# A change to a kernel

A Trainium2 kernel in raw Bass. Each change is traced through the code before it is run; then its result is given, and at the end why.

## The inputs

From the reference program:

~~~python
D_MODEL = 1024
BATCH = 1
SEQ = 1024
DEPTH = 1
DEC_BATCH = 1
DEC_SEQ = 64
PAST_LEN = 512
CHUNK = 64
CONV_W = 4
D_RNN = 1024
RG_BLOCKS = 8
RG_BW = D_RNN // RG_BLOCKS
RG_C = 8.0
D_ML = 2 * D_MODEL
H_ML = 8
DH_IN = D_ML // H_ML
DK = 128
DV = 256
D_FF = 4 * D_MODEL
EPS = 1e-6
IN_SIZES = (D_RNN, D_RNN, D_ML, D_ML, H_ML, H_ML, D_MODEL, D_MODEL)
D_IN_TOTAL = 2 * D_RNN + 2 * D_ML + 2 * H_ML + 2 * D_MODEL
kernel_name = 'hawk_mlstm_parallel_streaming_step'
~~~

The reference program's inputs, by name, type and shape:

~~~text
x_prompt: float32 [1, 1024, 1024]
x_sample: float32 [1, 64, 1024]
state_rglru_conv: float32 [1, 1, 3, 1024]
state_rglru_h: float32 [1, 1, 1024]
state_mlstm_conv: float32 [1, 1, 3, 2048]
state_mlstm_C: float32 [1, 1, 8, 256, 128]
state_mlstm_n: float32 [1, 1, 8, 128]
state_mlstm_m: float32 [1, 1, 8]
norm_mix: float32 [1, 1024]
w_in: float32 [1, 1024, 8208]
b_if: float32 [1, 16]
conv_rglru_w: float32 [1, 4, 1024]
conv_rglru_b: float32 [1, 1024]
rglru_wa: float32 [1, 8, 128, 128]
rglru_ba: float32 [1, 1024]
rglru_wx: float32 [1, 8, 128, 128]
rglru_bx: float32 [1, 1024]
rglru_lambda: float32 [1, 1024]
conv_mlstm_w: float32 [1, 4, 2048]
conv_mlstm_b: float32 [1, 2048]
mlstm_wq: float32 [1, 8, 256, 128]
mlstm_wk: float32 [1, 8, 256, 128]
mlstm_wv: float32 [1, 8, 256, 256]
w_branch_a: float32 [1, 1024, 1024]
w_branch_b: float32 [1, 2048, 1024]
w_out: float32 [1, 1024, 1024]
norm_mlp: float32 [1, 1024]
w_mlp_up: float32 [1, 1024, 4096]
w_mlp_down: float32 [1, 4096, 1024]
norm_final: float32 [1024]
~~~

## The kernel

This version passes the check below. Parts that the changes do not touch are left out, as marked.

~~~python
from contextlib import ExitStack
import numpy as np
import concourse.bass as bass
from concourse import mybir
F32 = mybir.dt.float32
F32R = mybir.dt.float32r
ACT = mybir.ActivationFunctionType
ALU = mybir.AluOpType
P = 128
D_MODEL = 1024
SEQ = 1024
DEC_SEQ = 64
# ... lines 13 to 22 left out
KB = D_MODEL // P
# ... lines 24 to 37 left out
CHUNK = 512
# ... lines 39 to 49 left out
W_GB = W_HEAD + PER_HEAD * LAST_HEAD + 2
GBS = KB - 1
W_OUT = W_GB + 2 * GBS
# ... lines 53 to 56 left out
D_PER_HEAD = 14
D_GB = D_HEAD + D_PER_HEAD * HEADS - 4
D_EARLY = D_GB
B_GROUPS = 2
B_UNITS = 4 * B_GROUPS
D_OUT = D_GB + 2 * KB
# ... lines 63 to 73 left out
A_GB, B_GB = A_HD + 4 * LAST_HEAD + 2, B_HD + 4 * LAST_HEAD + 2
A_WO, B_WO = A_GB + (GBS + 1) // 2, B_GB + GBS // 2
# ... lines 76 to 86 left out
FORMS = 7
B11, T1, T2, B21, T3, B22, T4 = range(FORMS)
P5, P6, P2, P7, P1, P3, P4 = range(1, FORMS + 1)
# ... lines 90 to 96 left out
QUARTERS = 7
# ... lines 98 to 118 left out
STORED = {B11: 0, T3: 1, B21: 2, B22: 3, T1: 4, T2: 5, T4: 6}
STORED_HI = {T1: 7, T4: 8}
KEPT = FORMS + len(SPLIT)
# ... lines 122 to 136 left out
XC, R, I, TH, G, SQ, H, GG = range(8)
IG, LF, EM, FF, MASK, MM, AR, EE = range(8)
ROWS_DVE, ROWS_ACT = 18, 7
FREE = 1
# ... lines 141 to 157 left out
def build(nc, x_t, small_d, rowmask_d, w_d, c0_d, rows_d, mixa_d, y_d, conv_d, hlast_d, c_d, n_d, m_d):
    outer = ExitStack()
    sb_in = lambda st, name, shape, dt=F32: st.enter_context(nc.sbuf_tensor(name, shape, dt))
    sb = lambda name, shape, dt=F32: sb_in(outer, name, shape, dt)
    sem = lambda name: outer.enter_context(nc.semaphore(name))
    ps = outer.enter_context(nc.psum_tensor("ps", [P, 8, BANK], F32))
    slot_a, slot_b = ps[:, 0:3, 0:TW], ps[:, 3:6, 0:TW]
    slots = [slot_a, slot_b]
    with ExitStack() as st:
        u_hi = sb_in(st, "u_hi", [P, KB, COLS], F32R)
        u_lo = sb_in(st, "u_lo", [P, KB, COLS], F32R)
    with ExitStack() as st:
        low = [[sb_in(st, f"form{f}_{part}", [P, 4, HALF], F32R) for part in ("hi", "lo")] for f in range(4)]
    with ExitStack() as st:
        last_x = sb_in(st, "last_x", [P, KB, 2, MC], F32R)
    with ExitStack() as st:
        b_low = [[sb_in(st, f"bform{f}_{part}", [P, 4, HB], F32R) for part in ("hi", "lo")] for f in range(4)]
    with ExitStack() as st:
# ... lines 176 to 178 left out
    w_raw = sb("w_raw", [P, 2, CHUNK])
    w_hi = sb("w_hi", [P, 2, CHUNK], F32R)
    w_lo = sb("w_lo", [P, 2, CHUNK], F32R)
    small = sb("small", [P, S_COLS])
# ... lines 183 to 188 stand in the diff
    hso = sb("hso", [P, KB, 2])
    nso = sb("nso", [P, HEADS, 2])
    mso = sb("mso", [HEADS, 2])
    less = sb("less", [P, KB])
    with ExitStack() as st:
        p0 = sb_in(st, "p0", [P, 4, COLS])
    with ExitStack() as st:
# ... lines 196 to 202 left out
        with ExitStack() as st2:
            rx_hi = sb_in(st2, "rx_hi", [P, COLS], F32R)
            rx_lo = sb_in(st2, "rx_lo", [P, COLS], F32R)
# ... lines 206 to 232 left out
    z_rows = acc[:, 0:2, :]
    with ExitStack() as st:
        b_high = [[sb_in(st, f"bform{f}_{part}", [P, 4, HB], F32R) for part in ("hi", "lo")] for f in range(4, 7)]
        b_rows = sb_in(st, "b_rows", [P, ROW_BUFS, COLS])
# ... lines 237 to 242 stand in the diff
        b_raw21 = sb_in(st, "b_raw21", [P, CHUNK])
# ... lines 244 to 249 stand in the diff
    with ExitStack() as st:
        act_hi = sb_in(st, "act_hi", [P, KB, COLS], F32R)
        act_lo = sb_in(st, "act_lo", [P, KB, COLS], F32R)
        tmp = sb_in(st, "tmp", [P, 4, COLS])
    with ExitStack() as st:
# ... lines 255 to 287 left out
    w_his = [w_hi[:, 0, :], w_hi[:, 1, :], hi2[:], hi3[:]]
    w_los = [w_lo[:, 0, :], w_lo[:, 1, :], lo2[:], lo3[:]]
# ... lines 290 to 292 left out
    res_t = [tmp[:, 0, 0:HALF]] * 3 + [tmp[:, 2, 0:HALF]]
    res_s = [tmp[:, 1, 0:HALF]] * 3 + [stage[:, 0, 0:HALF]]
    last_t3 = stage[:, 2, 0:HALF]
    squares = [tmp[:, 2, 0:MC]] * (KB - 1) + [stage[:, 1, 0:MC]]
# ... lines 297 to 304 stand in the diff
    kz = bc[:, 2, :]
    vt3 = vt[:].rearrange("p (c v) -> p c v", v=VW)
    conv1, conv2 = vt[:, 0:COLS], vt[:, COLS:2 * COLS]
    s_small, s_rowmask, s_raw0, s_raw1 = sem("small_in"), sem("rowmask_in"), sem("raw0_in"), sem("raw1_in")
# ... lines 309 to 311 left out
    s_chunk = sem("chunk_multiplied")
    s_drA, s_drB = sem("slot_a_drained"), sem("slot_b_drained")
    s_dr = [s_drA, s_drB]
# ... lines 315 to 318 left out
    s_sq, s_ssum, s_norm, s_std, s_rstd, s_nhi, s_nlo = [sem(n) for n in (
# ... lines 320 to 332 left out
    ao_st = [sem(f"mix_a_stored{j}") for j in range(2)]
# ... lines 334 to 346 left out
    g_sig, g_st = sem("gb_sigmoid"), sem("gb_stored")
# ... lines 348 to 355 left out
    r_raw22 = [sem(f"mlp_raw22_{j}") for j in range(2)]
    w_add, v_hi, v_lo = sem("weights_combined"), sem("weight_form_hi"), sem("weight_form_split")
    s_mm, s_snap, s_q = sem("product_done"), sem("partial_copied"), sem("quarter_out")
# ... lines 359 to 369 left out
    forms_d = nc.dram_tensor("hid_forms", (DOWN_GROUPS * KEPT, P, 4, HALF), F32, kind="Internal").ap()
# ... lines 371 to 396 left out
    def index(group, r, product):
        q = FORMS * 4 * group + FORMS * r + product
        if isinstance(group, int) and 4 * group + r == UNITS - 1 and product in (P3, P4):
            q -= 1
        return q
# ... lines 402 to 449 left out
    def last_raw_in(c):
        return [(r_raw11, 16 * UNITS + B_RAWS), (r_raw12, 16 * UNITS + B_RAWS), (r_raw21, 16 * UNITS + B_RAWS), (r_raw22[0], 8 * UNITS + B_RAWS // 2)][c % 4]
    def last_rstd(lo, hi, blocks):
        return rstd[:, lo:hi].rearrange("p (a c) -> p a c", a=1).broadcast_to([P, blocks, hi - lo])
    def b_index(t, product):
        q = FORMS * t + product
        if t == B_UNITS - 1 and product in (P3, P4):
            q -= 1
        return q
    def b_p1(t):
# ... lines 460 to 465 stand in the diff
        if k < 12:
            return b_rows[:, k % ROW_BUFS, :], h_in[k % ROW_BUFS], 16 * (k // ROW_BUFS) + 16
        return b_end_rows[:, k - 12, :], h_in[3], 64
    def loop(eng, n, body):
        with eng.Fori(0, n) as i:
            body(i)
    @block.sync
    def _(sp):
        sp.dma_start(w_raw[:, 0, :], w_d[0]).then_inc(s_raw[0], 16)
        sp.dma_start(small[:, S_GAIN:], small_d[:, S_GAIN:]).then_inc(s_x[0], 16)
        for j in range(KB):
# ... lines 477 to 479 left out
            elif j == 1:
# ... lines 481 to 487 left out
        def fetch(j, c, at):
            src = w_d[at:at + 1] if isinstance(at, int) else w_d[bass.ds(sp.snap(at), 1)]
            sp.wait_ge(s_wlo, j - 1)
            sp.dma_start(w_raw[:, c, :], src.rearrange("a p m -> p (a m)")).then_inc(s_raw[c], 16)
# ... lines 492 to 525 left out
        def raw(dst, n, inc):
            src = w_d[n:n + 1] if isinstance(n, int) else w_d[bass.ds(sp.snap(n), 1)]
            sp.dma_start(dst, src.rearrange("a p m -> p (a m)")).then_inc(inc, 16)
        def b_raw(dst, t, part, inc):
            group, r = divmod(t, 4)
            for first, end in ((0, 3), (3, 4)):
                at = D_HEAD + D_PER_HEAD * (4 * group + first) + (6 if 4 * group + first == LAST_HEAD else 10) + r
                src = w_d[at:at + D_PER_HEAD * (end - first - 1) + 1:D_PER_HEAD, :, part * P:(part + 1) * P]
                sp.dma_start(dst[:, first * P:end * P].rearrange("p (a m) -> p a m", m=P),
                             src.rearrange("a p m -> p a m")).then_inc(inc, 16)
        def b_load(f):
            sp.dma_start(b_form[f][1][:].bitcast(F32), y_forms_d[B_AT[f], :, 0:4, :]).then_inc(s_x[f + 1], 16)
        def b_row_load(k):
            dst, done, _ = b_row_buf(k)
            sp.dma_start(dst, (mixa_d if k % 2 else gbs_d)[k // 2]).then_inc(done, 16)
# ... lines 541 to 544 left out
        sp.wait_ge(s_chunk, W_GB)
# ... lines 546 to 548 left out
        b_load(T1)
        b_raw(b_raw21[:], 0, 2, r_raw21)
# ... lines 551 to 553 left out
        b_load(T2)
        gb_fetch(8, 10)
        sp.wait_ge(t_st, 16 * HEADS)
        b_raw(b_raw22[0][:], 0, 3, r_raw22[0])
# ... lines 558 to 561 left out
        sp.wait_ge(s_wlo, W_GB + 13)
        b_raw(raw11, 0, 0, r_raw11)
        sp.wait_ge(s_chunk, W_GB + 12)
        b_load(B21)
# ... lines 566 to 601 stand in the diff
        def late22_11(group, r):
            u, start = 4 * group + r, isinstance(group, int) and group == 0
            first, second = weights_at(group, r)
            if start and r == 0:
                sp.wait_ge(e_xy, 32 * 6)
                sp.wait_ge(e_zs, 32 * 3)
            else:
                sp.wait_ge(v_lo, FORMS * (u - 2) + P4 + 1 + B_PRODUCTS)
            raw(raw22s[r % 2], second + 1, r_raw22[r % 2])
            if start and r == 0:
                sp.wait_ge(s_wlo, W_MLP - 1)
            else:
                sp.wait_ge(w_add, 4 * u - 1 + B_ADDS)
            raw(raw11, first, r_raw11)
        def late21_12(group, r):
            u, start = 4 * group + r, isinstance(group, int) and group == 0
            first, second = weights_at(group, r)
            if not (start and r == 0):
                sp.wait_ge(v_lo, index(group, r, P7) - FORMS + 1 + B_PRODUCTS)
# ... lines 621 to 623 left out
            else:
                sp.wait_ge(w_add, 4 * u + B_ADDS)
# ... lines 626 to 633 left out
        def first_weights():
# ... lines 635 to 637 left out
            sp.wait_ge(s_chunk, W_MLP)
            late_forms(0)
            sp.wait_ge(w_add, 3 + B_ADDS)
# ... lines 641 to 645 left out
            sp.wait_ge(v_lo, index(0, 1, P7) - FORMS + 1 + B_PRODUCTS)
            raw(raw21, second, r_raw21)
            late_form(2, 1)
            sp.wait_ge(w_add, 4 + B_ADDS)
# ... lines 650 to 653 left out
        def up_weights(group):
            for r in range(4):
                u = 4 * group + r
                first = 32 * group + (D_MLP + 2 * r)
                sp.wait_ge(v_lo, index(group, r, P4) - 2 * FORMS + 1 + B_PRODUCTS)
                raw(raw22s[r % 2], first + 9, r_raw22[r % 2])
                sp.wait_ge(w_add, 4 * u - 1 + B_ADDS)
                raw(raw11, first, r_raw11)
                sp.wait_ge(v_lo, index(group, r, P7) - FORMS + 1 + B_PRODUCTS)
                raw(raw21, first + 8, r_raw21)
                sp.wait_ge(w_add, 4 * u + B_ADDS)
# ... lines 665 to 692 left out
        for c in range(2 * KB):
            if c < 2:
                sp.wait_ge(w_add, 4 * UNITS - 1 + c + B_ADDS)
            elif c < 4:
                sp.wait_ge(v_lo, index(ALL_GROUPS - 1, 3, P7) + 1 + B_PRODUCTS)
# ... lines 698 to 718 left out
    def _(pool):
# ... lines 720 to 723 left out
        def split(c, j, first):
            pool.wait_ge(s_raw[c], 16 * j + 16)
            if not first:
                pool.wait_ge(s_chunk, 2 * j + c - 1)
            nc.gpsimd.tensor_tensor(w_hi[:, c, :], w_raw[:, c, :], one, ALU.mult).then_inc(s_whi, 1)
# ... lines 729 to 738 left out
        pool.wait_ge(s_chunk, 2)
# ... lines 740 to 766 left out
            split(0, j + 4, False)
            split(1, j + 4, False)
        loop(pool, HEADS, head_chunks)
        for j in range(W_GB // 2 + 4, W_OUT // 2):
# ... lines 771 to 777 stand in the diff
            nc.gpsimd.tensor_tensor(out, x, y, op).then_inc(w_add, 1)
        def b_sum1(t):
            pool.wait_ge(r_raw21, 32 * t + 32)
            pool.wait_ge(r_raw22[t % 2], 32 * (t // 2) + 32)
            b_combine(b_sum[:], b_raw21[:], b_raw22[t % 2][:], ALU.add)
        def b_sum3(t):
            pool.wait_ge(r_raw11, 32 * t + 32)
            pool.wait_ge(w_add, 4 * t + 1)
            b_combine(b_raw21[:], raw11, b_raw21[:], ALU.subtract)
        def b_sum2(t):
            pool.wait_ge(v_lo, b_index(t, P5) + 1)
            b_combine(b_sum[:], b_sum[:], raw11, ALU.subtract)
        def b_sum4(t):
            pool.wait_ge(r_raw12, 32 * t + 32)
            pool.wait_ge(v_lo, b_index(t, P6) + 1)
            b_combine(b_sum[:], raw12, b_sum[:], ALU.subtract)
        def b_next(t):
            b_sum1(t)
            b_sum3(t)
            b_weight_lo(b_index(t, P5), b_sum[:])
            b_sum2(t)
            b_weight_lo(b_index(t, P6), b_sum[:])
            b_weight_lo(b_index(t, P2), raw12)
        b_weight_lo(0, raw11)
        b_next(0)
        for t in range(B_UNITS):
            final = t == B_UNITS - 1
            b_sum4(t)
            b_weight_lo(b_index(t, P7), b_raw21[:])
            if not final:
                b_weight_lo(b_p1(t + 1), raw11)
            b_weight_lo(b_index(t, P3), b_sum[:])
            b_weight_lo(b_index(t, P4), b_raw22[t % 2][:])
            if not final:
# ... lines 812 to 818 stand in the diff
            split(1, i + (W_OUT // 2 + 1), False)
        loop(pool, KB - 1, out_chunks)
        def lo(group, r, product, src):
            q, s = index(group, r, product), slot_of(group, r, product)
            pool.wait_ge(v_hi, q + 1 + B_PRODUCTS)
            nc.gpsimd.tensor_tensor(w_los[s], src, w_his[s].bitcast(F32), ALU.subtract).then_inc(v_lo, 1)
        def combine(out, a, b, op):
            nc.gpsimd.tensor_tensor(out, a, b, op).then_inc(w_add, 1)
        def sum1(group, r):
            u = 4 * group + r
            pool.wait_ge(r_raw21, 16 * u + 16 + B_RAWS)
            pool.wait_ge(r_raw22[r % 2], 32 * group + (16 * (r // 2) + 16) + B_RAWS // 2)
            combine(wsum[:], raw21, raw22s[r % 2], ALU.add)
        def sum3(group, r):
            pool.wait_ge(r_raw11, 16 * (4 * group + r) + 16 + B_RAWS)
            pool.wait_ge(w_add, 4 * (4 * group + r) + 1 + B_ADDS)
            combine(raw21, raw11, raw21, ALU.subtract)
        def sum2(group, r):
            pool.wait_ge(v_lo, index(group, r, P5) + 1 + B_PRODUCTS)
            combine(wsum[:], wsum[:], raw11, ALU.subtract)
        def sum4(group, r):
            pool.wait_ge(r_raw12, 16 * (4 * group + r) + 16 + B_RAWS)
            pool.wait_ge(v_lo, index(group, r, P6) + 1 + B_PRODUCTS)
            combine(wsum[:], raw12, wsum[:], ALU.subtract)
        def unit(group, r, final=False):
# ... lines 844 to 849 left out
            if not final:
                pool.wait_ge(v_lo, index(group, r, P3) + 1 + B_PRODUCTS)
# ... lines 852 to 859 left out
        def first_unit():
# ... lines 861 to 866 left out
            pool.wait_ge(v_lo, index(0, 0, P3) + 1 + B_PRODUCTS)
# ... lines 868 to 873 left out
        pool.wait_ge(v_hi, 1 + B_PRODUCTS)
        nc.gpsimd.tensor_tensor(w_los[0], raw11, w_his[0].bitcast(F32), ALU.subtract).then_inc(v_lo, 1)
# ... lines 876 to 878 left out
        pool.wait_ge(s_chunk, W_MLP)
# ... lines 880 to 904 left out
    def _(pe):
        def weight_block(slot, k, last_k, chunk, ws, off, last, rhs_hi, rhs_lo, before=None, done=None, parts=None):
            if chunk is not None:
                pe.wait_ge(s_wlo, chunk + 1)
            if before is not None:
                before(k)
            hi, lo = (w[:, off:off + P] for w in parts or (w_hi[:, ws, :], w_lo[:, ws, :]))
            terms = list(enumerate(((hi, rhs_hi), (hi, rhs_lo), (lo, rhs_hi))))
            order = [(n, t) for n in range(3) for t in range(TILES)]
            for n, t in order:
                w, r = terms[n][1]
                mm = nc.tensor.matmul(slots[slot][:, t, :], w, r(k)[:, t * TW:(t + 1) * TW],
                                      start=(k == 0 and n == 0), stop=(k == last_k and n == 2))
            if last:
                mm.then_inc(s_chunk, 1)
            elif k == last_k and done is not None:
                mm.then_inc(done, 1)
        def product(slot, blocks, rhs_hi, rhs_lo, before=None, done=None):
            for k, (chunk, ws, off, last) in enumerate(blocks):
                weight_block(slot, k, len(blocks) - 1, chunk, ws, off, last, rhs_hi, rhs_lo, before, done)
        def full(chunk):
            return [(chunk + k // 4 if k % 4 == 0 else None, k // 4, (k % 4) * P, k % 4 == 3) for k in range(KB)]
# ... lines 927 to 945 left out
        def first_block():
# ... lines 947 to 949 left out
            for n, (w, x) in enumerate(((hi, u_hi), (lo, u_hi), (hi, u_lo))):
                if n == 2:
                    pe.wait_ge(s_nlo, 1)
# ... lines 953 to 955 left out
        def first_xr(k):
            pe.wait_ge(s_nlo, k + 1)
# ... lines 958 to 1005 left out
        def ao(i):
            for half in range(2):
                pe.wait_ge(s_dr[half], (A_AO, B_AO)[half] + i)
                product(half, full(W_WPA + 4 * i + 2 * half), lambda k: ya_hi[:, k, :], lambda k: ya_lo[:, k, :],
                        before=lambda k: pe.wait_ge(r_ylo, k + 1 + FREE))
# ... lines 1011 to 1026 left out
        def head(h, final=False):
# ... lines 1028 to 1030 left out
            product(0, [(c0, 0, 0, False), (None, 0, P, False)], *C,
                    before=lambda k: pe.wait_ge(m_clo, 2 * h + k + 1), done=s_k_mm)
# ... lines 1033 to 1059 left out
            mm.then_inc(s_chunk, 1)
# ... lines 1061 to 1101 left out
        loop(pe, LAST_HEAD, head)
        head(LAST_HEAD, True)
        for i in range(GBS - 2):
            pe.wait_ge(s_dr[i % 2], (A_GB, B_GB)[i % 2] + i // 2)
            product(i % 2, full(W_GB + 2 * i), *U)
        for c in range(4):
            i = GBS - 2 + c % 2
            if c < 2:
                pe.wait_ge(s_dr[i % 2], (A_GB, B_GB)[i % 2] + i // 2)
            for k in range(4):
# ... lines 1112 to 1118 stand in the diff
                    pe.wait_ge(b_flo, b_lo_at(group, f, k // 2))
                w_h, w_l = (w[:, k * P:(k + 1) * P] for w in (b_his[s], b_los[s]))
                for n, (l, x) in enumerate(((w_h, b_form[f][0]), (w_h, b_form[f][1]), (w_l, b_form[f][0]))):
                    for lo, hi in HBT:
                        mm = nc.tensor.matmul(out[:, lo:hi], l, x[:, k, lo:hi],
                                              start=(k == 0 and n == 0), stop=(k == 3 and n == 2))
            mm.then_inc(s_mm, 1)
        b_multiply(0, B11, 0)
        pe.wait_ge(s_drA, A_WO)
        for t in range(B_UNITS):
            group, final = t // 4, t == B_UNITS - 1
            if t:
                pe.wait_ge(s_q, QUARTERS * t - 2)
            b_multiply(b_index(t, P5), T1, group)
            if t:
                pe.wait_ge(s_snap, t + 1)
            else:
                pe.wait_ge(s_drB, B_WO)
            b_multiply(b_index(t, P6), T2, group)
            if t:
                pe.wait_ge(s_q, QUARTERS * t - 1)
            b_multiply(b_index(t, P2), B21, group)
            if t:
                pe.wait_ge(s_q, QUARTERS * t)
            else:
                pe.wait_ge(s_snap, 1)
            b_multiply(b_index(t, P7), T3, group)
            pe.wait_ge(s_q, QUARTERS * t + 2)
            if not final:
                b_multiply(b_p1(t + 1), B11, (t + 1) // 4)
            b_multiply(b_index(t, P3), B22, group)
            pe.wait_ge(s_q, QUARTERS * t + 3)
# ... lines 1151 to 1161 stand in the diff
            for k in range(4):
                if ready is not None:
                    for made, count in ready(f, k):
                        pe.wait_ge(made, count)
# ... lines 1166 to 1170 left out
            mm.then_inc(s_mm, 1)
        def mean_square(group, r):
            b = 2 * slot_of(group, r, P4)
# ... lines 1174 to 1181 left out
        def unit(group, r, ready, ready_next, final=False):
            u = 4 * group + r
            start = isinstance(group, int) and group == 0
            if not (start and r == 0):
                pe.wait_ge(s_q, QUARTERS * u - 2 + B_QUARTERS)
            multiply(group, r, P5, ready)
            if not (start and r == 0):
                pe.wait_ge(s_snap, u + 1 + B_UNITS)
            multiply(group, r, P6, ready)
            if not (start and r == 0):
                pe.wait_ge(s_q, QUARTERS * u - 1 + B_QUARTERS)
            multiply(group, r, P2, ready)
            if start and r == 0:
                pe.wait_ge(s_snap, 1 + B_UNITS)
            else:
                pe.wait_ge(s_q, QUARTERS * u + B_QUARTERS)
            multiply(group, r, P7, ready)
            pe.wait_ge(s_q, QUARTERS * u + 2 + B_QUARTERS)
            if not final:
                multiply(group, r, P1, ready_next)
            if start and r in (1, 2):
                pe.wait_ge(s_q, QUARTERS * u + 3 + B_QUARTERS)
                mean_square(group, r)
            multiply(group, r, P3, ready)
            pe.wait_ge(s_q, QUARTERS * u + 3 + B_QUARTERS)
# ... lines 1207 to 1224 left out
        pe.wait_ge(v_lo, 1 + B_PRODUCTS)
        for k in range(4):
            pe.wait_ge(s_nlo, LO_AT[0, B11, k])
# ... lines 1228 to 1232 left out
        mm.then_inc(s_mm, 1)
# ... lines 1234 to 1254 left out
        for n in range(LAST_BANKS):
            if n % 2 == 0:
                pe.wait_ge(s_q, QUARTERS * (UNITS - 1) + (3, 5)[n // 2] + B_QUARTERS)
# ... lines 1258 to 1268 left out
        for k in range(0, KB, 2):
            pe.wait_ge(s_nlo, LO_LAST + k + 2)
# ... lines 1271 to 1294 left out
    def _(act):
        def a(out, in_, f, inc, **kw):
            nc.scalar.activation(out, in_, f, **kw).then_inc(inc, 1)
# ... lines 1298 to 1317 left out
        act.wait_ge(s_chunk, W_RG + 3)
        nc.scalar.activation(as3(rpre[:, TAIL:]), slots[RG_SLOT[0][XR]], ACT.Copy).then_inc(s_dr[RG_SLOT[0][XR]], 1)
# ... lines 1320 to 1328 left out
        def gates_out(n, half):
            wa, wx = RG_SLOT[half][WA], RG_SLOT[half][WX]
            act.wait_ge(s_r_mm, n + 1)
            nc.scalar.activation(as3(acc[:, R, :]), slots[wa], ACT.Sigmoid, bias=rp[:, 5:6]).then_inc(s_dr[wa], 1)
            act.wait_ge(s_chunk, W_RG + 7 * n + 7)
            nc.scalar.activation(as3(acc[:, I, :]), slots[wx], ACT.Sigmoid, bias=rp[:, 6:7]).then_inc(s_dr[wx], 1)
# ... lines 1335 to 1341 left out
        def rg(i, half, last):
# ... lines 1343 to 1356 left out
            if last:
                act.wait_ge(s_chunk, W_EARLY + 2)
                nc.scalar.activation(as3(rpre[:, 0:COLS]), slot_a, ACT.Copy).then_inc(s_drA, 1)
# ... lines 1360 to 1387 left out
        def ga_load(n, half):
            src = mixa_d[n:n + 1] if isinstance(n, int) else mixa_d[bass.ds(n, 1)]
            act.dma_start(ga[:, half, :], src.rearrange("a p c -> p (a c)")).then_inc(ga_in[half], 16)
        act.wait_ge(ga_st, 16 * KB)
        act.wait_ge(s_chunk, W_EARLY)
        for half in range(2):
            ga_load(half, half)
        def ao(i, half, last=False):
# ... lines 1396 to 1399 left out
            act.wait_ge(s_dr[half], (A_AO, B_AO)[half] + i + 1)
            act.dma_start(dst, ga[:, half, :]).then_inc(ao_st[half], 16)
            if not last:
                act.wait_ge(ao_st[half], 16 * i + 16)
# ... lines 1404 to 1435 left out
        def load_head(h):
            one = bass.ds(h, 1)
            src = rows_d[one].rearrange("a r c -> a (r c)")
            act.dma_start(bc[:, 0:2, :].rearrange("p r c -> p (r c)"),
                          src[:, 0:2 * COLS].broadcast_to([P, 2 * COLS])).then_inc(m_bc, 16)
            act.dma_start(csm[:, 0:DV], c0_d[one].rearrange("a p v -> p (a v)")).then_inc(m_c0, 16)
        act.wait_ge(s_chunk, W_X0 + 2)
        act.wait_ge(w_st, 48)
        for half in range(2):
            act.wait_ge(ao_st[half], 16 * KB // 2)
# ... lines 1446 to 1450 left out
        def head(h, last):
            c0 = W_HEAD + PER_HEAD * h
            em_row = rows_d[bass.ds(h, 1)].rearrange("a r c -> a (r c)")[:, 2 * COLS:]
            for cb in range(2):
                act.wait_ge(s_dr[cb], (A_HD, B_HD)[cb] + 4 * h)
                a(z_rows[:, cb, :], z_rows[:, cb, :], ACT.Sigmoid, m_zs)
            act.wait_ge(s_k_mm, h + 1)
            nc.scalar.activation(as3(kz), slot_a, ACT.Copy).then_inc(s_drA, 1)
            act.wait_ge(s_chunk, c0 + 1)
# ... lines 1460 to 1474 left out
            nc.scalar.activation(vt3[:, 0:6, 0:DV], some_v(0, 6), ACT.Copy).then_inc(s_drA, 1)
            act.wait_ge(s_va, 2 * h + 2)
            nc.scalar.activation(vt3[:, 6:7, 0:DV], some_v(3, 1), ACT.Copy).then_inc(m_vt6, 1)
            act.wait_ge(s_chunk, c0 + 2)
            nc.scalar.activation(vt3[:, 7:NCH, 0:DV], some_v(4, NCH - 7), ACT.Copy).then_inc(s_drB, 1)
# ... lines 1480 to 1506 left out
        loop(act, LAST_HEAD, lambda h: head(h, False))
        head(LAST_HEAD, True)
        def gate_store(n, row, count):
            a(acc[:, row, :], acc[:, row, :], ACT.Sigmoid, g_sig)
            act.wait_ge(g_sig, count)
            act.dma_start(gbs_d[n], acc[:, row, :]).then_inc(g_st, 16)
        def gb_out(i):
            act.wait_ge(s_dr[i % 2], (A_GB, B_GB)[i % 2] + i // 2 + 1)
            gate_store(i + 1, GB_ROW[i], i + 2)
        def b_form_hi(g, f):
            act.wait_ge(s_x[f + 1], 16 * g + 32)
            for half in range(2):
                hi, lo = (part[:, 2 * half:2 * half + 2, :] for part in b_form[f])
                a(hi, lo.bitcast(F32), ACT.Copy, b_fhi)
        def b_load(f):
            act.dma_start(b_form[f][1][:].bitcast(F32), y_forms_d[B_AT[f], :, 4:8, :]).then_inc(s_x[f + 1], 16)
# ... lines 1523 to 1529 stand in the diff
        gb_out(1)
        b_form_hi(0, B11)
        gb_out(2)
        b_form_hi(0, T1)
        gb_out(3)
        b_form_hi(0, T2)
# ... lines 1536 to 1540 left out
        act.wait_ge(w_add, 1)
        act.wait_ge(s_chunk, W_GB + 13)
        b_weight_hi(b_index(0, P5), b_sum[:])
        gb_out(5)
        b_form_hi(0, B21)
        act.wait_ge(w_add, 3)
        act.wait_ge(s_chunk, W_GB + 14)
# ... lines 1548 to 1552 left out
        def b_copy1(t):
            act.wait_ge(s_mm, b_p1(t) + 1)
            if t > 4:
                act.wait_ge(b_acc, 4 * (t - 5) + 2)
            elif t:
                act.wait_ge(s_q, QUARTERS * (t - 1) + 3)
            a(b_snap1[:], b_pairs[b_slot(b_p1(t))], ACT.Copy, s_snap)
        def mix_hi(n):
            act.wait_ge(f_row, 2 * n + 2)
            a(act_hi[:, n, :], acc[:, n, :], ACT.Copy, s_nhi)
        def b_step(t, step):
            if (t, step) == (0, 1):
                b_form_hi(0, B22)
            elif (t, step) == (0, 2):
                b_form_hi(0, T4)
            elif (t, step) == (2, 5):
                act.wait_ge(y_st, 32 * HEADS)
                act.wait_ge(t_st, 16 * HEADS)
                b_load(B11)
            elif t == 3 and step in (1, 2, 3):
                if step == 1:
# ... lines 1574 to 1597 stand in the diff
            final = t == B_UNITS - 1
            act.wait_ge(w_add, 4 * t + 2)
            b_weight_hi(b_index(t, P7), b_raw21[:])
            b_step(t, 0)
# ... lines 1602 to 1605 left out
            act.wait_ge(w_add, 4 * t + 4)
            b_weight_hi(b_index(t, P3), b_sum[:])
            b_step(t, 2)
            act.wait_ge(r_raw22[t % 2], 32 * (t // 2) + 32)
            b_weight_hi(b_index(t, P4), b_raw22[t % 2][:])
            b_step(t, 3)
            if not final:
                act.wait_ge(w_add, 4 * t + 5)
# ... lines 1614 to 1616 left out
                act.wait_ge(w_add, 4 * t + 7)
# ... lines 1618 to 1624 left out
        act.wait_ge(s_nlo, KB + KB)
        for half in range(2):
# ... lines 1627 to 1629 left out
        def w_form(group, r, product, src):
            q, s = index(group, r, product), slot_of(group, r, product)
            act.wait_ge(s_mm, q - WSLOTS + 1 + B_PRODUCTS)
# ... lines 1633 to 1637 left out
        def late_store(f, part, j, src, inc):
            act.dma_start(late_d[late_at(f, part) + j], src).then_inc(inc, 16)
        def upper(j):
            p, n = 2 * j, j
            act.wait_ge(s_dr[0], A_WO + j + 1)
# ... lines 1643 to 1652 left out
        def lower_hi(j):
            n = 4 + j
            act.wait_ge(s_dr[1], B_WO + j + 1)
# ... lines 1656 to 1658 left out
        def lower(j):
# ... lines 1660 to 1669 left out
            act.wait_ge(s_nlo, LO_AT[0, T2, j])
# ... lines 1671 to 1691 left out
        act.wait_ge(s_chunk, W_MLP - 1)
        a(w_his[0], raw11, ACT.Copy, v_hi)
        act.wait_ge(w_add, 1 + B_ADDS)
        act.wait_ge(s_chunk, W_MLP)
        a(w_his[1], wsum[:], ACT.Copy, v_hi)
        lower_hi(3)
        act.wait_ge(w_add, 3 + B_ADDS)
# ... lines 1699 to 1704 left out
        act.wait_ge(w_add, 2 + B_ADDS)
# ... lines 1706 to 1708 left out
        act.wait_ge(s_mm, 1 + B_PRODUCTS)
# ... lines 1710 to 1716 left out
        def store(group, r):
            act.wait_ge(h_step, STEPS * (4 * group + r) + STEPS)
            for src, first, n in ((hid_q[r % 2], 0, 4), (hid_t[r % 2], 4, 3), (hid_h[r % 2], 7, 2)):
                dst = forms_d[bass.ds(KEPT * group + first, n)][:, :, r, :]
                act.dma_start(dst.rearrange("f p c -> p f c"), src).then_inc(h_st[r % 2], 16)
# ... lines 1722 to 1727 left out
        def relu2(group, r, i):
            u, ap = 4 * group + r, hid_out(group, r)[(0, 3)[i]]
            act.wait_ge(s_q, QUARTERS * u + (3, 4)[i] + B_QUARTERS)
# ... lines 1731 to 1747 left out
        def load_split(v, f):
# ... lines 1749 to 1751 left out
            for part in range(2):
                src = forms_d[KEPT * (v - 1) + (STORED[f] if part else STORED_HI[f])]
                act.dma_start(form[f][part][:].bitcast(F32), src).then_inc(done, 16)
# ... lines 1755 to 1771 left out
        def last_weight(c):
            if c in (0, 1, 6):
                act.wait_ge(s_mm, index(ALL_GROUPS - 1, 3, {0: P2, 1: P7, 6: P3}[c]) + 1 + B_PRODUCTS)
            elif c == 10:
                act.wait_ge(s_mm, PRODUCTS + B_PRODUCTS)
# ... lines 1777 to 1782 left out
        def free1(group, r):
# ... lines 1784 to 1786 left out
            else:
                act.wait_ge(s_q, QUARTERS * u + 3 + B_QUARTERS)
        def unit(group, r, between=None, final=False):
            u, n = 4 * group + r, following(group, r)
            between = between if between is not None else (lambda step: None)
            act.wait_ge(w_add, 4 * u + 2 + B_ADDS)
# ... lines 1793 to 1798 left out
            act.wait_ge(w_add, 4 * u + 4 + B_ADDS)
            w_form(group, r, P3, wsum[:])
            between(2)
            act.wait_ge(r_raw22[r % 2], 32 * group + (16 * (r // 2) + 16) + B_RAWS // 2)
            w_form(group, r, P4, raw22s[r % 2])
            between(3)
            if not final:
                act.wait_ge(w_add, 4 * u + 5 + B_ADDS)
                w_form(*n, P5, wsum[:])
                between(4)
                act.wait_ge(s_mm, index(group, r, P1) + 1 + B_PRODUCTS)
                free1(group, r)
                copy1(u + 1, bank(group, r, P1))
                act.wait_ge(w_add, 4 * u + 7 + B_ADDS)
# ... lines 1813 to 1821 left out
        act.wait_ge(w_add, 4 + B_ADDS)
        w_form(0, 0, P3, wsum[:])
        act.wait_ge(r_raw22[0], 16 + B_RAWS // 2)
# ... lines 1825 to 1953 left out
    def _(dve):
# ... lines 1955 to 2003 left out
        for k, step in enumerate(steps[1:]):
# ... lines 2005 to 2132 left out
        dve.wait_ge(s_chunk, W_GATES + 2)
# ... lines 2134 to 2146 left out
        def ao(i, half):
            n = 2 * i + half
            dve.wait_ge(ao_sig, n + 1)
            dve.wait_ge(s_chunk, W_WPA + 2 * n + 2)
# ... lines 2151 to 2164 left out
        def xm(h, chunk, drained, between=lambda step: None, first=False):
            V.tensor_copy(bp[:].rearrange("p a b -> p (a b)"), small[:, bass.ds(16 * h + S_ML, 16)])\
                .then_inc(m_bp, 1)
            def xm_out(cb):
                dve.wait_ge(s_chunk, chunk + 2 * cb + 2)
# ... lines 2170 to 2172 left out
            for cb in range(2):
                other = between if cb else (lambda step: None)
                dve.wait_ge(s_dr[cb], drained[cb])
# ... lines 2176 to 2205 left out
        def z_out(h, chunk):
            for cb in range(2):
                dve.wait_ge(s_chunk, chunk + 2 * cb + 2)
# ... lines 2209 to 2294 left out
        def gb_out(i):
            dve.wait_ge(s_chunk, W_GB + 2 * i + 2 + (i == GBS - 2))
# ... lines 2297 to 2319 left out
        def b_quarter(t, product, out, part, count):
            q = b_index(t, product)
            dve.wait_ge(s_mm, q + 1)
            dve.wait_ge(s_q, QUARTERS * t + count)
            tt(out, b_pairs[b_slot(q)], part, ALU.add, s_q)
        def b_added(t, part, n, half, count, done):
            dve.wait_ge(s_q, QUARTERS * t + count)
# ... lines 2327 to 2332 left out
                if k:
                    dve.wait_ge(f_row, k)
                tt(acc[:, n, :], acc[:, n, :], buf, (ALU.mult, ALU.add)[k % 2], f_row)
        def mix_lo(n):
# ... lines 2337 to 2345 stand in the diff
                mix_row(2 * (t - 5) + 1)
        s1, s2 = b_snap1[:], b_snap2[:]
        for t in range(B_UNITS):
            n0, n1 = 2 * (t % 4), 2 * (t % 4) + 1
            b_quarter_part = (b_index(t, P6), b_index(t, P5))
            dve.wait_ge(s_mm, b_quarter_part[0] + 1)
            dve.wait_ge(s_snap, t + 1)
            if t:
                dve.wait_ge(s_q, QUARTERS * t)
            tt(s2, b_pairs[b_slot(b_quarter_part[0])], s1, ALU.add, s_q)
            dve.wait_ge(s_mm, b_quarter_part[1] + 1)
            dve.wait_ge(s_q, QUARTERS * t + 1)
            tt(b_snap4, b_pairs[b_slot(b_quarter_part[1])], s2, ALU.add, s_q)
            b_step(t, 1)
            if t < 4:
                if t == 0:
                    dve.wait_ge(g_st, 16 * KB)
# ... lines 2363 to 2398 left out
        def lo_scaled(f, j, src, n):
            dve.wait_ge(s_nhi, HI_AT[0, f, j])
            stt(form[f][1][:, j, :], src, gain2(n), form[f][0][:, j, :].bitcast(F32), ALU.mult, ALU.subtract, s_nlo)
        def lo_plain(f, j, src):
            dve.wait_ge(s_nhi, HI_AT[0, f, j])
            tt(form[f][1][:, j, :], src, form[f][0][:, j, :].bitcast(F32), ALU.subtract, s_nlo)
# ... lines 2405 to 2408 left out
        def res_ssum(p):
            dve.wait_ge(s_sq, KB + p + 1)
            tt(tmp[:, 3, 0:MC], tmp[:, 3, 0:MC], squares[p], ALU.add, s_ssum)
# ... lines 2412 to 2418 stand in the diff
            V.tensor_tensor(two(acc[:, n, 0:whole]), slots[half][:, 0:2, :], two(tmp[:, half, 0:whole]), ALU.add)
            V.tensor_tensor(acc[:, n, whole:SEQ], slots[half][:, 2, 0:SEQ - whole], tmp[:, half, whole:SEQ], ALU.add)
            tt(acc[:, n, SEQ:MC], slots[half][:, 2, SAMPLE0 - whole:TW], tmp[:, half, SAMPLE0:COLS], ALU.add, s_dr[half])
            dve.wait_ge(s_dr[half], (A_WO, B_WO)[half] + p // 2 + 1)
        def upper(j):
# ... lines 2424 to 2428 left out
            lo_scaled(B11, j, acc[:, n, FIRST], n)
            dve.wait_ge(o_e, 4 * j + 1)
            lo_plain(T1, j, scratch)
# ... lines 2432 to 2468 left out
        def mm_done(group, r, product):
            dve.wait_ge(s_mm, index(group, r, product) + 1 + B_PRODUCTS)
        def partials(group, r):
            u = 4 * group + r
            mm_done(group, r, P6)
            dve.wait_ge(s_snap, u + 1 + B_UNITS)
            tt(as2(snap2[:]), bank(group, r, P6), as2(snap1[:]), ALU.add, s_q)
            mm_done(group, r, P5)
            dve.wait_ge(s_q, QUARTERS * u + 1 + B_QUARTERS)
            tt(as2(snap4), bank(group, r, P5), as2(snap2[:]), ALU.add, s_q)
        def quarter(group, r, product, out, part, count):
            mm_done(group, r, product)
            dve.wait_ge(s_q, QUARTERS * (4 * group + r) + count + B_QUARTERS)
# ... lines 2482 to 2484 left out
        def relu2(group, r, i):
            u, ap = 4 * group + r, hid_out(group, r)[(1, 2)[i]]
            dve.wait_ge(s_q, QUARTERS * u + (6, 7)[i] + B_QUARTERS)
# ... lines 2488 to 2517 left out
        def up_unit(group, r, prev, extra=None):
# ... lines 2519 to 2522 left out
            dve.wait_ge(s_q, QUARTERS * (4 * group + r) + B_QUARTERS)
# ... lines 2524 to 2580 left out
        for r in range(4):
# ... lines 2582 to 2587 left out
            dve.wait_ge(s_q, QUARTERS * u + B_QUARTERS)
# ... lines 2589 to 2606 left out
        def direct(group, r, product, n, half, part, count, over):
            mm_done(group, r, product)
            dve.wait_ge(s_q, QUARTERS * (4 * group + r) + max(count, over) + B_QUARTERS)
            tt(as2(acc[:, n, (FIRST, SECOND)[half]]), bank(group, r, product), as2(part), ALU.add, s_q)
        def mixed(u, part, half, n, count, done):
            dve.wait_ge(s_q, QUARTERS * u + count + B_QUARTERS)
# ... lines 2613 to 2618 left out
        for r in range(4):
            u = 4 * group + r
            dve.wait_ge(s_q, QUARTERS * u + B_QUARTERS)
# ... lines 2622 to 2640 left out
        for group in range(UP_GROUPS + 1, ALL_GROUPS):
            for r in range(4):
                u, part1, part2 = 4 * group + r, snap1[:], snap2[:]
                final = (group, r) == (ALL_GROUPS - 1, 3)
                dve.wait_ge(s_q, QUARTERS * u + B_QUARTERS)
# ... lines 2646 to 2727 left out
def kernel(**inputs):
# ... lines 2729 to 2807 left out
    made = {k: nc.dram_tensor("out_" + k, s, F32, kind=kind).ap() for k, s, kind in (
# ... lines 2809 to 2829 left out
~~~

## The check

Each version is built for the chip and then run in the instruction-level simulator with its race detector on. The run must end, and the outputs must be finite and agree with the reference within bounds. A version can fail by a data race, a semaphore race, a deadlock, NaN or inf, wrong values, a read of memory that it has not written, or a refusal by the build. The simulator fills memory that was never written with NaN and refuses most reads of bytes that still belong to an earlier tile.

## Change 1, to the kernel above

~~~diff
--- before.py
+++ after.py
@@ -183,6 +183,9 @@
     ones = sb("ones", [P, P])
     eps_c = sb("eps_c", [P, 1])
     warm = sb("warm", [P, 1])
+    with ExitStack() as st:
+        b_hi4 = sb_in(st, "b_hi4", [P, CHUNK], F32R)
+        b_lo4 = sb_in(st, "b_lo4", [P, CHUNK], F32R)
     rstd2 = sb("rstd2", [P, COLS])
     rstd = rstd2[:, 0:COLS]
     cso = sb("cso", [P, 24, 6])
@@ -237,6 +240,8 @@
         b_hi3 = sb_in(st, "b_hi3", [P, CHUNK], F32R)
         b_lo3 = sb_in(st, "b_lo3", [P, CHUNK], F32R)
         sb_in(st, "gap9", [P, COLS - 2 * CHUNK])
+        with ExitStack() as st2:
+            b_lo5 = sb_in(st2, "b_lo5", [P, CHUNK], F32R)
         b_sum = sb_in(st, "b_sum", [P, CHUNK])
         b_hi2 = sb_in(st, "b_hi2", [P, CHUNK], F32R)
         b_lo2 = sb_in(st, "b_lo2", [P, CHUNK], F32R)
@@ -244,6 +249,8 @@
         sb_in(st, "gap10", [P, 2 * COLS - 4 * CHUNK])
         with ExitStack() as st2:
             t_sums = sb_in(st2, "t_sums", [P, 4, HB])
+        with ExitStack() as st2:
+            b_hi5 = sb_in(st2, "b_hi5", [P, CHUNK], F32R)
         b_raw22 = [sb_in(st, f"b_raw22_{j}", [P, CHUNK]) for j in range(2)]
         b_snap1 = sb_in(st, "b_snap1", [P, HB])
         b_snap2 = sb_in(st, "b_snap2", [P, HB])
@@ -297,8 +304,8 @@
     def as2(ap):
         return ap.rearrange("p (a b) -> p a b", a=2)
     b_form = {B11: b_high[0], T1: b_high[1], T2: b_high[2], B21: b_low[0], B22: b_low[1], T3: b_low[2], T4: b_low[3]}
-    b_his = [w_hi[:, 0, :], w_hi[:, 1, :], b_hi2[:], b_hi3[:]]
-    b_los = [w_lo[:, 0, :], w_lo[:, 1, :], b_lo2[:], b_lo3[:]]
+    b_his = [w_hi[:, 0, :], w_hi[:, 1, :], b_hi2[:], b_hi3[:], b_hi4[:], b_hi5[:]]
+    b_los = [w_lo[:, 0, :], w_lo[:, 1, :], b_lo2[:], b_lo3[:], b_lo4[:], b_lo5[:]]
     b_pairs = [ps[:].rearrange("p a b -> p (a b)")[:, 1024 * j + 238:1024 * j + 238 + HB] for j in range(4)]
     b_snap4 = small[:, 0:HB]
     y_quarters = z_rows.rearrange("p a (b c) -> p (a b) c", b=2)
@@ -460,6 +467,9 @@
         return b_index(t - 1, P1) if t else 0
     def b_slot(q):
         return (q + 3) % 4
+    def b_weights(q):
+        last = (b_index(B_UNITS - 1, P7), b_index(B_UNITS - 1, P3))
+        return 4 + last.index(q) if q in last else b_slot(q)
     def b_lo_at(g, f, half):
         return 2 * (FORMS * g + B_ORDER.index(f)) + half + 1
     def b_row_buf(k):
@@ -566,36 +576,44 @@
         b_load(T3)
         sp.wait_ge(s_wlo, W_GB + 14)
         b_raw(raw12, 0, 1, r_raw12)
+        b_raw(b_raw22[1][:], 1, 3, r_raw22[1])
         sp.wait_ge(s_chunk, W_GB + 14)
         b_load(B22)
         b_load(T4)
-        sp.wait_ge(g_st, 16 * KB)
-        b_row_load(0)
-        sp.wait_ge(ao_st[0], 16 * KB // 2)
-        sp.wait_ge(ao_st[1], 16 * KB // 2)
-        b_row_load(1)
-        b_row_load(2)
         for t in range(1, B_UNITS + 1):
             if t < B_UNITS:
                 if t > 1:
                     sp.wait_ge(v_lo, b_index(t - 2, P4) + 1)
-                b_raw(b_raw22[t % 2][:], t, 3, r_raw22[t % 2])
+                    b_raw(b_raw22[t % 2][:], t, 3, r_raw22[t % 2])
                 sp.wait_ge(w_add, 4 * t - 1)
                 b_raw(raw11, t, 0, r_raw11)
                 sp.wait_ge(v_lo, b_index(t - 1, P7) + 1)
                 b_raw(b_raw21[:], t, 2, r_raw21)
                 sp.wait_ge(w_add, 4 * t)
                 b_raw(raw12, t, 1, r_raw12)
+            if t == 1:
+                sp.wait_ge(g_st, 16 * KB)
+                b_row_load(0)
+                sp.wait_ge(ao_st[0], 16 * KB // 2)
+                sp.wait_ge(ao_st[1], 16 * KB // 2)
+                b_row_load(1)
+                b_row_load(2)
             if t > 5:
                 n = t - 6
                 for k in range(4 * n + 3, min(4 * n + 7, 12)):
                     sp.wait_ge(f_row, k - 2)
                     b_row_load(k)
+        sp.wait_ge(w_add, 4 * B_UNITS - 1)
+        fetch(W_OUT, 0, D_OUT)
+        sp.wait_ge(w_add, 4 * B_UNITS)
+        sp.wait_ge(v_lo, b_index(B_UNITS - 1, P2) + 1)
+        fetch(W_OUT + 1, 1, D_OUT + KB)
         sp.wait_ge(s_mm, b_index(B_UNITS - 1, P2) + 1)
         for k in range(12, 16):
             b_row_load(k)
-        sp.wait_ge(w_add, 4 * B_UNITS)
-        with sp.Fori(0, KB // 2) as j:
+        fetch(W_OUT + 2, 0, D_OUT + 1)
+        fetch(W_OUT + 3, 1, D_OUT + KB + 1)
+        with sp.Fori(1, KB // 2) as j:
             for n in range(2):
                 for q in range(2):
                     fetch(4 * j + (W_OUT + 2 * n + q), q, 2 * j + (D_OUT + KB * n + q))
@@ -771,7 +789,7 @@
             split(0, j, False)
             split(1, j, False)
         def b_weight_lo(q, src):
-            s = b_slot(q)
+            s = b_weights(q)
             pool.wait_ge(v_hi, q + 1)
             nc.gpsimd.tensor_tensor(b_los[s], src, b_his[s].bitcast(F32), ALU.subtract).then_inc(v_lo, 1)
         def b_combine(out, x, y, op):
@@ -812,7 +830,7 @@
                 pool.wait_ge(v_lo, b_index(t, P3) + 1)
                 b_next(t + 1)
         for c in range(2):
-            pool.wait_ge(s_mm, b_index(B_UNITS - 1, (P7, P3)[c]) + 1)
+            pool.wait_ge(s_mm, (b_index(B_UNITS - 2, P4), b_index(B_UNITS - 1, P5))[c] + 1)
             split(c, W_OUT // 2, False)
         def out_chunks(i):
             split(0, i + (W_OUT // 2 + 1), False)
@@ -1112,7 +1130,7 @@
                 weight_block(i % 2, 4 * (c // 2) + k, KB - 1, W_GB + 2 * (GBS - 2) + c if k == 0 else None, c % 2, k * P,
                              k == 3, *U)
         def b_multiply(q, f, group):
-            s, out = b_slot(q), b_pairs[b_slot(q)]
+            s, out = b_weights(q), b_pairs[b_slot(q)]
             pe.wait_ge(v_lo, q + 1)
             for k in range(4):
                 if k % 2 == 0:
@@ -1151,11 +1169,17 @@
             b_multiply(b_index(t, P4), T4, group)
         A = (lambda k: act_hi[:, k, :], lambda k: act_lo[:, k, :])
         pe.wait_ge(s_q, QUARTERS * B_UNITS - 1)
-        def wo(i):
+        for c in range(4):
+            half = c % 2
+            if c < 2:
+                pe.wait_ge(s_dr[half], (A_WO, B_WO)[half])
+            for k in range(4):
+                weight_block(half, 4 * (c // 2) + k, KB - 1, W_OUT + c if k == 0 else None, half, k * P, k == 3, *A,
+                             before=lambda k: pe.wait_ge(s_nlo, KB + k + 1))
+        with pe.Fori(1, KB // 2) as i:
             for half in range(2):
                 pe.wait_ge(s_dr[half], (A_WO, B_WO)[half] + i)
-                product(half, full(W_OUT + 4 * i + 2 * half), *A, before=lambda k: pe.wait_ge(s_nlo, KB + k + 1))
-        loop(pe, KB // 2, wo)
+                product(half, full(W_OUT + 4 * i + 2 * half), *A)
         def multiply(group, r, product, ready):
             s, f, out = slot_of(group, r, product), OPERAND[product], bank(group, r, product)
             pe.wait_ge(v_lo, index(group, r, product) + 1 + B_PRODUCTS)
@@ -1523,7 +1547,7 @@
         def b_weight_hi(q, src):
             if q >= 4:
                 act.wait_ge(s_mm, q - 3)
-            a(b_his[b_slot(q)], src, ACT.Copy, v_hi)
+            a(b_his[b_weights(q)], src, ACT.Copy, v_hi)
         act.wait_ge(g_u, 1)
         gate_store(0, EARLY_ROW, 1)
         gb_out(0)
@@ -1574,24 +1598,24 @@
                     b_form_hi(1, B11)
                 act.wait_ge(s_mm, b_index(3, (P5, P6, P2)[step - 1]) + 1)
                 b_load((T1, T2, B21)[step - 1])
+                if step == 3:
+                    b_form_hi(1, T1)
             elif (t, step) == (3, 4):
                 act.wait_ge(s_mm, b_index(3, P7) + 1)
                 b_load(T3)
-                b_form_hi(1, T1)
+                b_form_hi(1, T2)
             elif (t, step) == (3, 5):
-                b_form_hi(1, T2)
+                b_form_hi(1, B21)
             elif (t, step) == (3, 6):
                 act.wait_ge(s_mm, b_index(3, P3) + 1)
                 b_load(B22)
-                b_form_hi(1, B21)
+                b_form_hi(1, T3)
             elif (t, step) == (4, 0):
                 act.wait_ge(s_mm, b_index(3, P4) + 1)
                 b_load(T4)
             elif (t, step) == (4, 1):
-                b_form_hi(1, T3)
+                b_form_hi(1, B22)
             elif (t, step) == (4, 2):
-                b_form_hi(1, B22)
-            elif (t, step) == (4, 3):
                 b_form_hi(1, T4)
         b_copy1(0)
         for t in range(B_UNITS):
@@ -2337,9 +2361,9 @@
             dve.wait_ge(s_nhi, KB + n + 1)
             tt(act_lo[:, n, :], acc[:, n, :], act_hi[:, n, :].bitcast(F32), ALU.subtract, s_nlo)
         def b_step(t, step):
-            f = {(0, 1): B22, (0, 2): T4, (3, 1): B11, (3, 3): T1, (3, 4): T2, (3, 5): B21,
-                 (4, 1): T3, (4, 2): B22, (4, 3): T4}.get((t, step))
-            if f is not None:
+            made = {(0, 1): (B22,), (0, 2): (T4,), (3, 1): (B11,), (3, 3): (T1, T2), (3, 4): (B21,), (3, 5): (T3,),
+                    (4, 1): (B22,), (4, 2): (T4,)}
+            for f in made.get((t, step), ()):
                 b_form_lo(int(t > 0), f)
             if t >= 5 and step == 1:
                 mix_row(2 * (t - 5))
@@ -2412,7 +2436,7 @@
             dve.wait_ge(s_ssum, KB - 1 + p + 1)
         def res_out(p):
             n, half = ROWS[p], p % 2
-            dve.wait_ge(s_chunk, W_OUT + 2 * p + 2)
+            dve.wait_ge(s_chunk, W_OUT + 2 * p + 2 + (p == 0))
             dve.wait_ge(g_in[half], 16 * (p // 2) + 16)
             whole = 2 * TW
             two = lambda ap: ap.rearrange("p (a b) -> p a b", a=2)
~~~

### Trace

1. The hunks in order:
- New `b_hi4`/`b_lo4` in a closed stack directly under `rstd2`.
- New `b_lo5` in a closed stack directly under `b_sum`.
- New `b_hi5` in a closed stack directly under `b_raw22[0]`.
- `b_his`/`b_los` grow to six entries.
- `b_weights(q)` sends the last unit's P7 and P3 weights to entries 4 and 5.
- SP: the load of `b_raw22[1]` for t=1 moves earlier, the first three row loads move after t=1's weights, and the first output fetches move earlier in a new chunk order.
- Pool and PE use `b_weights`. The waits before `split(c, W_OUT // 2)` change.
- PE: the first pair of output products is interleaved over slots a and b.
- ACT and DVE: the `b_form` hi/lo steps for group 1 move.
- `res_out` waits one chunk more for p=0.

2. Indices. `b_index(7, .)` gives P5=50, P6=51, P2=52, P7=53, P3=54, P4=55 (the last two less one). `b_slot` is `(q+3)%4`, giving 1, 2, 3, 0, 1, 2. P7 and P3 formerly used `w_hi` 0 and 1. Their last other users are now q=49 (`b_index(6, P4)`) in slot 0 and q=50 (P5 of t=7) in slot 1. The new Pool waits are `s_mm` 50 and 51. PE issues products in q order, and the Trainium skill's TensorE page says matmuls complete in program order. Both overwrites are closed by those waits.

3. Remaining reuse: P4 (q=55) takes slot 2, and ACT waits for `s_mm` 52, which covers q=51. Entries 4 and 5 are each written once. The PSUM output still uses `b_pairs[b_slot(q)]`, so the drain waits keep their meaning.

4. Does `b_lo5` destroy `b_sum` too early? Both are [P, CHUNK] at one start. P3's lo is `tensor_tensor(b_los[5], b_sum, b_hi5, subtract)`, an in-place elementwise form at equal addresses, like `b_combine(b_sum[:], b_sum[:], ...)`. ACT's read of `b_sum` precedes through `v_hi`. For t=7, `final` skips `b_next`, so nothing reads `b_sum` later. Closed.

5. `b_hi5` over `b_raw22[0]`: that buffer last serves t=6. ACT writes `b_hi5` after `w_add` 32, which is `b_sum4(7)`. That had waited for `v_lo` 52, beyond the lo of q=49. SP loads only odd t=7 last, into `b_raw22[1]`. The source of P4(7) is `b_raw22[1]`. Closed.

6. `b_hi4`+`b_lo4` take 4096 bytes under `rstd2`, [P, COLS]. `gap9` has width `COLS - 2 * CHUNK`, so COLS is at least 1024 and the pair stays inside `rstd2`, short of `cso`. Uses of `rstd` between the first normalisation and the MLP are in left-out lines. The printed use, `last_rstd`, is a late one.

7. Later aliases. The stack holding `b_lo5` and `b_hi5` is followed by `act_hi`, `act_lo`, `tmp`. With `b_high` taking 24 HB columns and three row buffers, `b_sum` starts in `tmp[:, 0]` and `b_hi2` is beside it. `b_hi2` is read by P4(7), later than P3(7). A residual load into `tmp[:, 0]` therefore already has to follow P4(7), which covers `b_lo5`. `b_hi5` lies in `tmp[:, 2]`, first used for squares after `res_out`, whose matmuls follow P3(7).

8. Early `b_raw22[1]` load. It aliases `t_sums`. SP has already passed `sp.wait_ge(t_st, 16 * HEADS)`, the same wait that guards `b_raw22[0]`. The count stays 32 for t=1, 64 for t=3; inside the loop t=1 no longer issues one. Closed.

9. Moved row loads: they come after t=1's raws, whose waits (`w_add` 3, `v_lo` P7(0)+1, `w_add` 4) do not need DVE to mix rows. The buffers are not consumed before t=5. No cycle.

10. Output fetches. `w_raw[:, 0]` (presumably `raw11`) is last read by `b_sum2(7)`, `w_add` 31: the wait is `4 * B_UNITS - 1` = 31. `raw12` is read by P2(7) lo and `b_sum4(7)`: waits are `v_lo` 53 and `w_add` 32. `fetch(W_OUT+2, 0)` waits for `s_wlo` W_OUT+1, the first split; `fetch(W_OUT+3, 1)` waits for the second. The loop then starts at j=1 with W_OUT+4. No gap, no repeat.

11. Contents. Old order was D_OUT, D_OUT+1, D_OUT+KB, D_OUT+KB+1. The new fetches are D_OUT (c=0), D_OUT+KB (c=1), D_OUT+1 (c=2), D_OUT+KB+1 (c=3). PE takes half 0 k 0..3, half 1 k 0..3, half 0 k 4..7, half 1 k 4..7, with `ws` equal to `half`. They match. `start` occurs once per bank at k=0, and slots a and b share no bank. Half 0 ends at count W_OUT+3, which is `res_out(0)`'s new wait; half 1 at W_OUT+4, p=1's wait.

12. Does c=1 write slot b too early? Slot b is banks 3..5. Pair 2 (P4(7)) starts at column 2286, banks 4 and 5. `s_q` 55 covers P3's drain; the PE waits of `7t-2`, `7t-1`, `7t` show that P4's drain is the seventh, 56. `s_dr[1]` at B_WO was met long before. Formerly half 0's k=7 wait, `s_nlo` 2*KB, also preceded slot b. Now c=1 has only `s_nlo` KB+1..KB+4.

13. Who posts `s_nlo` KB+1? `mix_lo(0)` on DVE, after `s_nhi` KB+1 from `mix_hi(0)`. ACT's printed `b_step` ends at (4, 2) with no `mix_hi`, and DVE's `b_step` calls `mix_row` but no `mix_lo`. Both calls are in left-out lines, at or after the unit bodies. If `mix_lo` runs after the unit loop, the strict-FIFO DVE has drained P4(7) before posting KB+1. The printed lines do not show a `mix_lo` before that drain. The order is likely but not proved.

14. Forms of group 1. ACT hi order is B11, T1, T2, B21, T3, B22, T4, as before, so `b_fhi` and `b_flo` counts hold. Each hi follows ACT's own `s_mm` wait for that form's last product: T1 at (3,3), T2 at (3,4), B21 at (3,5), T3 at (3,6) after P7(3), B22 at (4,1), T4 at (4,2).

15. Deadlock test. DVE (3,3) needs T2 hi from ACT (3,4), which needs `s_mm` 26, P7(3), gated by `s_q` 21. That is met. DVE (3,4) needs ACT (3,5), after `b_copy1(4)`, which asks `s_q` 24; formerly T2 at DVE (3,4) depended on the same ACT step. DVE (3,5) needs ACT (3,6), with `s_mm` 28; B21 formerly hung on that step. (4,1) and (4,2) depend on equal ACT steps. No new cycle.

16. PE's loop from i=1 drops the `s_nlo` waits; c=2 has already waited up to 2*KB on the same queue. The later chunk splits wait for `s_chunk` W_OUT+1 and W_OUT+2, the releases of `ws` 0 and 1 by c=0 and c=1.

17. No fault is established. The riskiest access is the c=1 matmul into slot b against the DVE read of P4(7), closed by `pe.wait_ge(s_nlo, KB + k + 1)` provided `mix_lo` follows the last drain. A data race there would be the first failure otherwise. The forecast is a pass.

Verdict before the run: it passes the check (chance of passing: 77 in 100).

### Result

The version failed with a data race.

~~~text
PsumBankConflict: PSUM bank conflict (core 0): PE WRITE(ps) and the earlier DVE READ(ps) both use PSUM bank 4, partitions 0-31, and nothing orders them: the earlier instruction is DVE instruction #984 and engine PE is only synchronized with DVE instructions through #978.
Prior Instruction I-16081 : DVE TensorTensor wait:S[quarter_out]>=54 out=[dt.float32@b_snap2_set:[[546, 128], [1, 546]]] in=[dt.float32@ps_set+2286:[[4096, 128], [1, 546]], dt.float32@b_snap2_set:[[546, 128], [1, 546]]] op=AluOpType.add  update:S[quarter_out]++1
Current Instruction I-6790 :  PE Matmult out=[dt.float32@ps_set+2048:[[4096, 128], [1, 364]]] in=[dt.float32r@act_hi_set+364:[[8736, 128], [1, 364]], dt.float32r@w_hi_set+512:[[1024, 128], [1, 128]]] start_tensor_calc=True stop_tensor_calc=False tile_size=(128, 128) tile_position=(0, 0) 
~~~

## Trying a fix

Steps 12 and 13 found this access: PE's `start=True` write at 2048 is c=1 in bank 4; DVE #984, reading 2286, is P4(7)'s drain. The `s_nlo` waits do not cover it. A repair can wait for `s_q` 56 before slot b, leaving slot a at 55.

~~~diff
--- before.py
+++ after.py
@@ -1174,4 +1174,6 @@
             if c < 2:
                 pe.wait_ge(s_dr[half], (A_WO, B_WO)[half])
+            if c == 1:
+                pe.wait_ge(s_q, QUARTERS * B_UNITS)
             for k in range(4):
                 weight_block(half, 4 * (c // 2) + k, KB - 1, W_OUT + c if k == 0 else None, half, k * P, k == 3, *A,
~~~

P4(7)'s drain is the 56th `s_q` increment, so the wait orders DVE #984 before every write to slot b. That drain needs only P4(7)'s matmuls, already issued by PE, and earlier quarters, so no cycle is seen. Slot a still starts at 55. The remaining risk is a second fault hidden behind this one, most likely in the reuse of `rstd2` or `tmp`, whose guards stand partly in left-out lines. Chance of passing: 85 in 100.

The patched version passed the check.

The pass confirms that waiting for `s_q` 56 ends the race and brings no deadlock; the patched version was not run on a chip. The lines of the drain itself are left out: its place as the 56th increment is read from PE's printed waits and is borne out by the pass. The drain needs more than the try named, since it also stands behind the earlier work in DVE's in-order queue. The patch cures the fault. It gives up the overlap of `c == 1` with the last drain: its bank 3 matmuls wait too, although the drain reads only banks 4 and 5, while `c == 0` still starts at 55. The remaining hunks passed together; no run tested one alone, so none is proven separately.

## Why change 1 failed

In the kernel before the change, slot b was written after all eight `s_nlo` waits of half 0, up to `2*KB`. The last of them evidently ordered the drain, though the `mix_lo` call that posts it stands in left-out lines; interleaving the halves left only those up to `KB + 4` in front. The rule is the Trainium skill's PSUM page: two engines on one bank and quadrant must be ordered. A chip would be exposed too: overlap raises `PSUM_COLLISION`.

The trace in hindsight. Steps 12 and 13 located the exact pair, then step 17 treated it as closed "provided `mix_lo` follows the last drain". Step 13 had called that likely but not proved, and step 17 forecast a pass on it. The run refutes it: the `s_nlo` values that PE had waited for did not order it after the drain.

Printed code already made the proviso doubtful. In unit 7, `n0, n1 = 2 * (t % 4), 2 * (t % 4) + 1` gives rows 6 and 7, while `mix_row(2 * (t - 5))` handles row 0 at t = 5, and `mix_hi(0)` waits only for `f_row` 2. Nothing printed ties `mix_lo(0)` to the drain of unit 7. The explicit count, 55, is one short of the seventh drain, as step 12 had itself worked out; the patched version supplies the missing one.

To carry over. When the order of writes to PSUM or of the waits before them changes, recheck that the first write to each bank is ordered after the bank's previous reader, by that reader's own count or by a wait that provably follows it. A wait that merely stood earlier in the old order may have been the only protection, and an unproved "provided" must not close the step.
